# A change to a kernel

A Trainium2 kernel in Tile. Each change is traced through the code before it is run; then its result is given, and at the end why.

## The inputs

From the reference program:

~~~python
D_MODEL = 1024
BATCH = 1
SEQ = 512
DEPTH = 1
N_META = 16
D_FF = 2816
RET_HEADS = 4
RET_DK = 256
RET_DV = 512
RET_CHUNK = 128
ATT_HEADS = 8
ATT_DH = 128
IDX_HEADS = 8
IDX_DH = 64
TOPK_MAX = 256
DSA_QBLOCK = 32
ROPE_THETA = 10000.0
EPS = 1e-6
RET_QK = RET_HEADS * RET_DK
RET_V = RET_HEADS * RET_DV
ATT_W = ATT_HEADS * ATT_DH
IDX_Q = IDX_HEADS * IDX_DH
IN_SPLITS = (RET_QK, RET_QK, RET_V, RET_V, ATT_W, ATT_W, ATT_W, IDX_Q, IDX_DH, IDX_HEADS, D_MODEL, D_MODEL)
D_IN = sum(IN_SPLITS)
kernel_name = 'hybrid_retention_dsa_macaron'
_drawn_inputs = setup_inputs
def setup_inputs(seed: int = 0) -> dict:
    key = jax.random.key(seed)
    ks = jax.random.split(key, 16)
    f32 = jnp.float32
    def dense(k, fan_in, fan_out):
        return jax.random.normal(k, (DEPTH, fan_in, fan_out), f32) * fan_in ** -0.5
    def gain(k, shape):
        return 1.0 + 0.02 * jax.random.normal(k, shape, f32)
    return {
        'x': jax.random.normal(ks[0], (BATCH, SEQ, D_MODEL), f32),
        'meta_tokens': jax.random.normal(ks[1], (N_META, D_MODEL), f32),
        'ffn1_norm': gain(ks[2], (DEPTH, D_MODEL)),
        'ffn1_w_gate': dense(ks[3], D_MODEL, D_FF),
        'ffn1_w_up': dense(ks[4], D_MODEL, D_FF),
        'ffn1_w_down': dense(ks[5], D_FF, D_MODEL),
        'mix_norm': gain(ks[6], (DEPTH, D_MODEL)),
        'w_in': dense(ks[7], D_MODEL, D_IN),
        'w_ret_out': dense(ks[8], RET_V, D_MODEL),
        'w_att_out': dense(ks[9], ATT_W, D_MODEL),
        'w_mix_out': dense(ks[10], D_MODEL, D_MODEL),
        'ffn2_norm': gain(ks[11], (DEPTH, D_MODEL)),
        'ffn2_w_gate': dense(ks[12], D_MODEL, D_FF),
        'ffn2_w_up': dense(ks[13], D_MODEL, D_FF),
        'ffn2_w_down': dense(ks[14], D_FF, D_MODEL),
        'final_norm': gain(ks[15], (D_MODEL,)),
    }
def setup_inputs(seed=0):
    import zlib
    import numpy as np
    out = dict(_drawn_inputs(seed))
    spreads = {}
    factors = {'ffn1_norm': 5.001, 'mix_norm': 3.563, 'ffn2_norm': 7.467, 'final_norm': 2.86}
    for name, (base, spread) in spreads.items():
        noise = np.random.default_rng([zlib.crc32(name.encode()), seed]).standard_normal(out[name].shape)
        drawn = base * np.exp(spread * noise) if base else spread * noise
        out[name] = __import__('jax').numpy.asarray(drawn.astype(out[name].dtype))
    for name, factor in factors.items():
        out[name] = (out[name] * factor).astype(out[name].dtype)
    return out
~~~

## The kernel

This version passes the check below. Parts that the changes do not touch are left out, as marked.

~~~python
import math
from contextlib import ExitStack
import numpy as np
import concourse.bass as bass
import concourse.tile as tile
from concourse import mybir
from concourse.masks import make_identity
from concourse._compat import with_exitstack
F32 = mybir.dt.float32
F32R = mybir.dt.float32r
AF = mybir.ActivationFunctionType
ALU = mybir.AluOpType
PSUM = bass.MemoryType.PSUM
DRAM = bass.MemoryType.DRAM
P = 128
D = 1024
KD = D // P
S = 512
NM = 16
T = S + NM
TX = 576
WPAD = 64
# ... lines 23 to 40 left out
KQ = [0, 112, 240, 256, 496]
UB = 240
# ... lines 43 to 68 left out
def kernel_body(ctx: ExitStack, tc: tile.TileContext, x, meta, g1, wg1, wu1, wd1, gm,
# ... lines 70 to 77 left out
    def pool(name, bufs=1, space=None, side=None):
# ... lines 79 to 81 left out
        return tc.tile_pool(name=name, bufs=bufs, reuse_waits="tile", **kw)
    cpool = ctx.enter_context(tc.tile_pool(name="cpool", bufs=1))
    xpool = ctx.enter_context(tc.tile_pool(name="xpool", bufs=1))
    wpool = ctx.enter_context(tc.tile_pool(name="wpool", bufs=2))
    dpool = ctx.enter_context(tc.tile_pool(name="dpool", bufs=1, space=DRAM))
# ... lines 87 to 95 left out
    def split(src, hi, lo, eng=nc.vector):
        nc.scalar.activation(hi, src, AF.Copy)
        eng.tensor_tensor(lo, src, hi.bitcast(F32), ALU.subtract)
    def split_gain(src, gain, hi, lo):
        ins = nc.scalar.activation(hi, src, AF.Identity, scale=gain)
        nc.vector.scalar_tensor_tensor(lo, src, gain, hi.bitcast(F32), ALU.mult, ALU.subtract)
        return ins
    w_at = [8]
    def load_w(src, nk, n):
        raw = wpool.tile([P, 2048], F32, tag="raw", name="raw", bufs=2)
# ... lines 106 to 108 left out
    def split_w(v, eng=nc.vector):
        nk, n = v.shape[1], v.shape[2]
        hi = wpool.tile([P, 1024 + WPAD], F32R, tag="whi", name="whi", bufs=3)[:, w_at[0] :]
        lo = wpool.tile([P, 1024 + WPAD], F32R, tag="wlo", name="wlo", bufs=3)[:, w_at[0] :]
        hv = hi[:, : nk * n].rearrange("p (k c) -> p k c", k=nk)
        lv = lo[:, : nk * n].rearrange("p (k c) -> p k c", k=nk)
        split(v, hv, lv, eng)
        return hv, lv
    def mm3(outs, w, xs, nk, first=True, last=True, onto=False, between=()):
        wh, wl = w
        for k in range(nk):
# ... lines 120 to 123 left out
            for i, (a, b) in enumerate(((wh, xh), (wh, xl), (wl, xh))):
                for o, sl in outs:
                    nc.tensor.matmul(o, a[:, k, :], b[:, sl], start=first and k == 0 and i == 0,
# ... lines 127 to 143 left out
    def new_x(k, at=0):
# ... lines 145 to 157 left out
    def tmp():
        if tp.get("make"):
            return tp["make"]()
        return tp["pool"].tile([P, T], F32, tag="tmp", name="tmp", bufs=tp["bufs"])
    def folded(ssum, f, t, n=S):
# ... lines 163 to 165 left out
        nc.vector.tensor_tensor(ssum[up, :n], ssum[up, :n], t[up], ALU.add)
# ... lines 167 to 180 left out
    def rstd_of(col, n, dim, dst, sp, psum, tail, apart=False):
        nb = -(-n // P)
        ms = sp.tile([P, 5], F32, tag="ms", name="ms", bufs=2)
        nc.vector.tensor_scalar(ms[:, :nb], col[:, :nb], 1.0 / dim, EPS, ALU.mult, ALU.add)
# ... lines 185 to 216 left out
    def add_square(h, ssum, first, tpool, n=T, bufs=2, eng=nc.gpsimd):
        if first:
            nc.scalar.activation(ssum[:, :n], h, AF.Square)
        else:
            sq = tpool.tile([P, wide(n)], F32, tag="sq", name="sq", bufs=bufs)
            nc.scalar.activation(sq[:, :n], h, AF.Square)
            eng.tensor_tensor(ssum[:, :n], ssum[:, :n], sq[:, :n], ALU.add)
# ... lines 224 to 238 left out
    nc.gpsimd.memset(xlast, 0.0)
    def new_ident2(p):
        tp["ident2"] = p.tile([P, P // 2], F32, tag="ident2", name="ident2")
        nc.gpsimd.tensor_tensor(tp["ident2"], ident[:, : P // 2], ident[:, P // 2 :], ALU.add)
    def in_two(src, hi, lo):
# ... lines 244 to 280 stand in the diff
        def __init__(self, n, width, wg, wu):
            self.n, self.th, self.width, self.wg, self.wu = n, n // 2, width, wg, wu
            self.one, self.two = slice(0, n // 2), slice(n // 2, n)
            self.hid, self.xn, self.ts, self.behind = {}, [], {}, []
        def wsum(self):
            return self.sums.tile([P, 4 * self.n], F32, tag="wsum", name="wsum", bufs=2)
        def room(self, name):
            return self.rooms.tile([P, 4, self.th], F32, tag=name, name=name, bufs=2)
# ... lines 289 to 297 left out
        def hidden(self, f, src, which=(0, 1)):
# ... lines 299 to 305 left out
            return in_two(src, *(hid[f, 2] if len(which) == 2 else hid[f + which[0]]))
        def spare(self, c, name):
            return self.hidp.tile([P, 2, self.width], F32, tag=f"h{c}2", name=name)[:, :, : self.n]
        def gate_of(self, src, t, norm):
            nc.vector.tensor_tensor(t, src, norm, ALU.mult)
            nc.scalar.activation(t, t, AF.Silu)
            nc.vector.tensor_tensor(t, t, norm, ALU.mult)
            return t
# ... lines 314 to 318 left out
        def new_scaled(self):
            self.xn.append(self.wsum().rearrange("p (k t) -> p k t", k=4))
# ... lines 321 to 325 left out
        def add_t(self, n, a, b):
            self.ts[n] = self.room(("g", "st")[n % 2 == 0])
            nc.vector.tensor_tensor(self.ts[n], a, b, ALU.subtract)
        def split_t(self, n):
            split(self.ts[n], *self.tsum(n))
# ... lines 331 to 333 left out
        def moving(self, name):
# ... lines 335 to 337 left out
            k0, sl = {"B11": (0, self.one), "B21": (4, self.one), "B22": (4, self.two)}[name]
            return lambda k: tuple(t[:, sl] for t in xs(k + k0))
# ... lines 340 to 343 left out
        def seven(self, src_w, f, take, soon=False):
            d, th = {}, self.th
            c1, c2 = slice(0, P), slice(P, 2 * P)
            def product(ps, w, j, name, first):
                mm3([(ps[:, :th], slice(0, th))], [t[:, j : j + 4, :] for t in w], self.moving(name), 4, first, True, not first)
            def copy(name, ps):
                d[name] = self.rooms.tile([P, th], F32, tag=name, name=name, bufs=2)
                nc.scalar.activation(d[name], ps[:, :th], AF.Copy)
            def pre1():
                d["raw"] = load_w(src_w[:, f * P : (f + 2) * P], KD, 2 * P)
            def pre2():
                raw = d["raw"]
                s = d["s"] = self.wsum()[:, : 16 * P].rearrange("p (a k c) -> p a k c", a=4, k=4)
                nc.vector.tensor_tensor(s[:, 1], raw[:, :4, c2], raw[:, 4:, c2], ALU.add)
# ... lines 358 to 362 left out
            def run1(w, lower):
                d["X"], d["Z"], d["Y"] = (self.bank(f"psq{c}") for c in "XZY")
                product(d["X"], w, 0, "B11", True)
                copy("p1", d["X"])
                lower()
                product(d["Z"], w, 4, "B21", True)
                take(0, d["Z"], d["p1"])
                self.catch_up()
            def run2(w, lower):
                product(d["X"], w, 0, "T2", False)
                copy("u2", d["X"])
                lower()
                product(d["Y"], w, 4, "T1", True)
                copy("p5", d["Y"])
            def run3(w, lower):
                product(d["X"], w, 0, "T3", False)
                take(3, d["X"], d["p5"])
                lower()
                self.next_sum4()
                product(d["Y"], w, 4, "B22", False)
                take(1, d["Y"], d["u2"])
            def run4(w, lower):
                product(d["X"], w, 0, "T4", False)
                if not soon:
                    lower()
                take(2, d["X"], None)
# ... lines 389 to 394 left out
        def pair_steps(self, f, soon):
            d, th = {}, self.th
            def take_gate(i, ps, other):
                if i == 0:
                    d["g"], d["st"] = self.room("g"), self.room("st")
                g, st = d["g"], d["st"]
                if other is not None:
                    nc.vector.tensor_tensor(g[:, i], ps[:, :th], other, ALU.add)
# ... lines 403 to 408 left out
            def take_up(i, ps, other):
                if i == 0:
                    d["u"] = self.room("g")
                u, st = d["u"], d["st"]
                tiles = u.rearrange("p (a b) t -> p a (b t)", a=2)
                if other is not None:
                    nc.vector.tensor_tensor(u[:, i], ps[:, :th], other, ALU.add)
# ... lines 416 to 437 left out
    if True:
# ... lines 439 to 465 left out
        half = (slice(0, D // 2), slice(D // 2, D))
        xt = [st_pool.tile([n, D], F32, tag=f"xt{b}", name=f"xt{b}") for b, (_, n) in enumerate(bounds)]
# ... lines 468 to 477 left out
        first_raw = [wpool.tile([P, 2048], F32, tag="raw", name="raw", bufs=2)[:, : KD * P]
                     .rearrange("p (k c) -> p k c", k=KD) for _ in range(2)]
        lo, hi = slice(0, 4), slice(4, 8)
        for cs, ks in zip(half, (lo, hi)):
# ... lines 482 to 485 left out
        for b in range(2, 5):
            load_x(b, slice(0, D))
# ... lines 488 to 514 left out
        def new_w():
            return [wpool.tile([P, 1024 + WPAD], F32R, tag=n, name=n, bufs=3)[:, w_at[0] : w_at[0] + 1024]
                    .rearrange("p (k c) -> p k c", k=KD) for n in ("whi", "wlo")]
# ... lines 518 to 533 left out
        junk = st_pool.tile([P, D], F32, tag="junk", name="junk")
        with tc.manual_schedule(engines={mybir.EngineType.PE, mybir.EngineType.Activation, mybir.EngineType.DVE}):
# ... lines 536 to 544 left out
            first = [turned(0, (0, 2)), turned(0, (1, 3))]
            taken(first[0], 0)
            taken(first[1], 0)
            weights(0, lo)
# ... lines 549 to 551 left out
            first += [turned(0, (4, 6)), turned(0, (5, 7))]
            gate_part(0, 0, (0, 1), (2,))
            taken(first[0], 1)
            taken(first[1], 1)
            gate_part(0, 0, (2,))
            gate_part(0, 0, (3,))
            weights(0, hi)
            keep_busy(2)
            taken(first[2], 0)
            taken(first[3], 0)
# ... lines 562 to 564 left out
            kept(first[0], True)
            for k in range(6):
                gate_part(1, 0, (k,), (0, 1))
            taken(first[2], 1)
            taken(first[3], 1)
            kept(first[1], True)
# ... lines 571 to 575 left out
            kept(first[2], False)
            taken(second[0], 0)
            kept(second[0], False)
            kept(first[3], True)
# ... lines 580 to 612 left out
            norm = rstd_of(sums, T, D, R, fp, lambda: psr, 0)
# ... lines 614 to 633 left out
        with tc.manual_schedule(engines=BUSY):
# ... lines 635 to 648 left out
            ts = s1.spare("h", "t")
# ... lines 650 to 667 left out
            ts = s1.spare("h", "t")
# ... lines 669 to 679 left out
        def down(f0, nf, taken_by):
            raws = {}
            steps = []
            for c in range(KD):
# ... lines 684 to 688 left out
                def run(w, lower, c=c):
# ... lines 690 to 707 left out
        steps = down(0, 4, keep_sums)
# ... lines 709 to 717 left out
        first, second = slice(0, 2 * P), slice(2 * P, 4 * P)
# ... lines 719 to 728 left out
        def room(name):
# ... lines 730 to 736 left out
        loads = {0: 2, 2: 2, 4: 1, 5: 2, 7: 2}
# ... lines 738 to 755 left out
        ts = {}
# ... lines 757 to 767 left out
        def early_step(i):
# ... lines 769 to 773 left out
            def run(w, lower):
# ... lines 775 to 858 left out
        class Values:
# ... lines 860 to 909 left out
            def steps(self, nxt, beside):
# ... lines 911 to 913 left out
                def step(i):
# ... lines 915 to 919 left out
                    def run(w, lower):
# ... lines 921 to 925 left out
                            d["Z"] = [sm_tile("psvZ") for _ in range(2)]
# ... lines 927 to 942 left out
                                nc.vector.tensor_tensor(r, d["Z"][t].rearrange("p (c d) -> p c d", c=4), r, ALU.add)
# ... lines 944 to 960 left out
        def gate_step(c0, i):
# ... lines 962 to 964 left out
            def run(w, lower):
# ... lines 966 to 978 left out
        pipe = steps_through(steps)
# ... lines 980 to 1017 left out
    w_at[0] = 0
# ... lines 1019 to 1024 left out
    def rope_swap(ps, cos, sin, half, n, eng=nc.gpsimd):
        a, b = tmp(), tmp()
        av, bv = a[:, :n], b[:, :n]
        for r in range(0, P, 2 * half):
            lo, hi = slice(r, r + half), slice(r + half, r + 2 * half)
# ... lines 1030 to 1080 left out
    def split_values(raw, parts, apart=False):
        src, (hi, lo) = raw[:, 2:4], (p[:, 2:4, :] for p in parts)
        split(raw[:, :2], *(p[:, :2, :] for p in parts))
        nc.scalar.activation(hi, src, AF.Copy)
        late = lambda: nc.vector.tensor_tensor(lo, src, hi.bitcast(F32), ALU.subtract)
# ... lines 1086 to 1097 left out
        at = [32 * i for i in range(1, 3) if order[i] == "h"][0]
        nc.scalar.activation(t[at : at + NM], src, AF.Copy)
        at = 32 * order.index("l")
# ... lines 1101 to 1118 left out
    if True:
# ... lines 1120 to 1130 left out
            heads[0]["raw"] = [rt.tile([P, S], F32, tag="to", name="vraw", bufs=4) for _ in range(4)]
# ... lines 1132 to 1142 left out
        def index_queries(i):
            late = slice(P, S)
# ... lines 1145 to 1206 left out
        def decayed(h):
# ... lines 1208 to 1210 left out
            for kb in range(5):
# ... lines 1212 to 1220 left out
                u0 = UB + NM + KQ[kb] - kb * P
# ... lines 1222 to 1244 left out
            t = rt.tile([P, S], F32, tag="to", name="to", bufs=4)
# ... lines 1246 to 1289 left out
        def tiles(key, src, c0, n, nk=KD, width=P):
# ... lines 1291 to 1301 left out
        def pair():
            next(picks["pairs"], None)
        def proj(name, sl, between, behind):
            def run(w, lower):
# ... lines 1306 to 1317 left out
        def gates_of(h):
# ... lines 1319 to 1348 left out
                    picks["steps"] = select_steps()
# ... lines 1350 to 1365 left out
            if h == 0:
                run0 = runs[0]
                def first(w, lower):
# ... lines 1369 to 1380 left out
        def queries_keys(h):
# ... lines 1382 to 1400 left out
            def k0(ps):
# ... lines 1402 to 1414 left out
            inside = ((2, pair), (4, pair), (6, pair)) if h == 1 else ()
            return (steps_of(tiles(("rq", h), w_in, OFF_RQ + h * DK, 2), [proj("psrq", REAL, ((5, pair),) if h == 1 else (), q0), proj("psrq", REAL, (), q1)])
                    + steps_of(tiles(("rk", h), w_in, OFF_RK + h * DK, 2), [proj("psrk", None, (), k0), proj("psrk", None, inside, k1)]))
        def outputs(h, beside):
            def step(i):
                def run(w, lower):
                    if h == 0 and i == 0:
                        ixs.close()
                        ap = mx["acc"] = accs.enter_context(pool("acc", 1, side="right"))
                        acc_r.extend(ap.tile([P, S], F32, tag=f"accr{c}", name=f"accr{c}") for c in range(KD))
# ... lines 1425 to 1435 left out
                    for j in range(2):
# ... lines 1437 to 1445 left out
                        else:
                            TT(a, ps, a, ALU.add)
# ... lines 1448 to 1450 left out
                return run
# ... lines 1452 to 1488 left out
        with tc.manual_schedule(engines=BUSY):
            for _ in range(4):
                next(pipe)
# ... lines 1492 to 1518 left out
        with tc.manual_schedule(engines=BUSY):
            for _ in pipe:
# ... lines 1521 to 1523 left out
        raw = vr["raw"]
# ... lines 1525 to 1542 left out
    with pool("ao") as ao:
        vo = [ao.tile([P, AH, S], F32R, tag=f"vo{i}", name="vo") for i in range(2)]
        ao_parts = [(vo[0][:, c, :], vo[1][:, c, :]) for c in range(AH)]
        with pool("at") as at:
# ... lines 1547 to 1556 left out
            land = [at.tile([P, S - q0], F32, tag=f"land{kb}", name=f"land{kb}") for kb, q0 in enumerate(Q0)]
            land.append(at.tile([NM, NM], F32, tag="land4", name="land4"))
# ... lines 1559 to 1584 left out
            def score(j, q, k):
# ... lines 1586 to 1598 left out
                nc.vector.tensor_tensor_reduce(s[:, :n], sv, bias[j], 1.0, MARK, ALU.add,
# ... lines 1600 to 1612 left out
            def turn(h):
                for j in (2, 1, 0, 3):
                    m = min(-(-(NM + P * (j + 1)) // 32), 16)
                    nc.vector.transpose(cross[:, :m, j, :], prob[j][:, : 32 * m].rearrange("p (b k) -> p b k", k=32))
                nc.vector.transpose(crosst, prob[3][:, S : S + 32])
                d = pd[h % 2]
                for a in range(4):
                    nc.gpsimd.dma_start(d.rearrange("(b i) a c -> a i b c", i=32)[a],
                                        cross[32 * a : 32 * a + 32].rearrange("p b j c -> p b (j c)"))
                nc.gpsimd.dma_start(land[4], crosst[96 : 96 + NM, NM:])
            def turned(h):
                for kb, q0 in enumerate(Q0):
                    nc.sync.dma_start(land[kb].rearrange("p (a c) -> p a c", a=4),
                                      pd[h % 2, kb * P : (kb + 1) * P, :, q0 // 4 :])
            def turned_parts():
                parts = []
                for kb, q0 in enumerate(Q0):
                    ph, pl = part_tiles(kb, S - q0)
                    split(land[kb], ph, pl)
                    parts.append((ph, pl))
                split_rows(land[4], tp["p"][:, :NM], "hlh")
                return parts
            def weigh_turned(h, parts, v):
# ... lines 1636 to 1645 left out
                split(*(t.rearrange(f"p ({o}) -> p a j c", a=4, j=4) for o, t in zip(("a j c", "j a c", "j a c"), (ps, *ao_parts[h]))))
# ... lines 1647 to 1688 left out
            for h in range(AH):
# ... lines 1690 to 1709 left out
                if h == 1:
                    vrs.close()
                    crp = crs.enter_context(pool("cross", 1, side="right"))
                    cross = crp.tile([P, 16, 4, 32], F32, tag="cross", name="cross")
                    for j in range(3):
                        nc.gpsimd.memset(cross[:, 4 * j + 5 :, j, :], 0.0)
                if 0 < h and more:
                    turn(h)
# ... lines 1718 to 1728 left out
        mgp = mgs.enter_context(pool("mgp", 1, side="right"))
        mg = []
        def mo_raw(c):
            def pre():
                if c % 2 == 0:
# ... lines 1734 to 1740 stand in the diff
            tp.update(pool=ou, bufs=3)
            sa = []
            n_left = ga.at
            while ga.at < ga.n:
                sa.append(gate_a(sm_tile("psga")))
            cols = Cols(w_ao, 0, KD)
            for c in range(KD):
# ... lines 1748 to 1756 left out
                nc.vector.tensor_tensor(t, t, acc_r[c], ALU.add)
                if c > 5:
                    next(pipe)
                    next(pipe)
# ... lines 1761 to 1765 left out
    hTok = [hpool.tile([P, D], F32, tag=f"hTok{b}", name=f"hTok{b}") for b in range(4)]
# ... lines 1767 to 1774 left out
    late, f2 = [], {}
    def catch_up():
        now, late[:] = late[:], []
        for do in now:
            do()
    def to_tokens(c, hc):
        half, j = divmod(c, 4)
        for g in range(2):
            t = hTok[2 * half + g]
            nc.vector.transpose(t.rearrange("p (b j i) -> p b j i", j=4, i=32)[:, :, j, :],
                                hc[:, g * 2 * P : (g + 1) * 2 * P].rearrange("p (b i) -> p b i", i=32))
            if j == 3:
                for a in range(4):
                    nc.gpsimd.dma_start(hx[g * 2 * P : (g + 1) * 2 * P, half, a].rearrange("(b q) e -> q b e", q=32),
# ... lines 1789 to 1791 left out
        where, tag = ((omp, "hc0"), (omp, "hc1"), (bp, "caus"), (bp, "score3"))[c % 4]
        hcs[c] = where.tile([P, S], F32, tag=tag, name="hc")
        nc.gpsimd.dma_start(hcs[c], hd[c])
    hts = dpool.tile([2, 2, 4 * P, 4, 64], F32, name="hts")
# ... lines 1796 to 1803 stand in the diff
            self.order = self.FIRST if self.first else self.LATER
        def load(self, n):
            src, r0 = (wg2, wu2)[int(n[0]) - 1], (int(n[1]) - 1) * 4 * P
            t = self.q[n] = places.tile([P, 4, S], F32, tag=f"w{n}", name=f"w{n}")[:, :, : self.n]
# ... lines 1808 to 1810 left out
        def wsum(self, n, j):
            q = self.q
            if n == 1 and j == 0:
                q["s"] = places.tile([P, 4, S], F32, tag="ws", name="ws")[:, :, : self.n]
            o, a, b, op = {1: ("s", "21", "22", ALU.add), 2: ("11", "s", "11", ALU.subtract),
                           3: ("21", *(("22", "11"), ("11", "21"))[self.first], ALU.subtract), 4: ("12", "12", "11", ALU.subtract)}[n]
            TT(*(q[t][:, j : j + 2] for t in (o, a, b)), op)
        def tokens(self, name, k, t):
            ts = slice(t * P, (t + 1) * P)
            if name[0] == "T" and name != "T1":
                return [p[:, int(name[1]) - 2, k, ts] for p in f2["tt"]]
# ... lines 1822 to 1828 stand in the diff
            t = f2["rooms"].tile([P, 1024], F32, tag=f"r{c}", name=name)
            self.room[c] = t.rearrange("p (t c) -> p t c", t=2)[:, :, : self.n]
            return self.room[c]
        def copy(self, c, name, bank):
            nc.scalar.activation(self.new_room(c, name), self.d[bank], AF.Copy)
        def add(self, c, bank):
            TT(self.room[c], self.d[bank], self.room[c], ALU.add)
        def silu(self, c, half):
            t = self.room[c]
            for i in range(2):
                nc.scalar.activation(t[:, i], t[:, i], AF.Silu, scale=rcol[:, 2 * half + i : 2 * half + i + 1])
# ... lines 1840 to 1864 stand in the diff
        def steps(self, posts):
            def step(i):
                n, name, bank_ = self.order[i // 2]
                j, onto = i % 2 * 2, bank_ in [p[2] for p in self.order[: i // 2]]
                def run(w, lower):
                    if i == 0 and self.first:
# ... lines 1871 to 1874 left out
                    for t in range(2):
# ... lines 1876 to 1878 left out
                                nc.tensor.matmul(ps[:, t], a, b[:, k, :], start=not onto and j + k + m == 0,
                                                 stop=j + k == 3 and m == 2, skip_group_check=onto)
                        if t == 0:
                            lower()
# ... lines 1883 to 1889 stand in the diff
    def enter():
        oms.close()
        mgs.close()
        accs.close()
        sel.close()
        mixps.close()
        f2["ps"] = ctx.enter_context(pool("f2ps", 1, PSUM))
        f2["rooms"] = ctx.enter_context(pool("rooms2", 1))
        f2["h4"] = ctx.enter_context(pool("h4", 1))
        f2["later"] = ExitStack()
        tt = f2["later"].enter_context(pool("tt2", 1))
        f2["tt"] = [tt.tile([P, 3, 4, 2 * P], F32R, tag=f"t{c}", name=f"t{c}") for c in "hl"]
    ts1 = RR[:, :1024].rearrange("p (k t) -> p k t", k=4)
    tsum = {}
    def first_t(k):
# ... lines 1905 to 1911 stand in the diff
            TT(tsum[2], xn[1][:, :, two], ts1, ALU.subtract)
        elif n == 3:
            TT(tsum[3], xn[1][:, :, two], xn[0][:, :, two], ALU.subtract)
        else:
            TT(tsum[2], xn[1][:, :, one], tsum[2], ALU.subtract)
    def split_t(n):
        late.append(in_two(tsum[2 if n == 4 else n], *(t[:, n - 2] for t in f2["tt"])))
    def squares(b):
        nc.scalar.activation(RR[:, :1024], hTok[b], AF.Square, accum_out=tok[:, b : b + 1])
    def token_norm():
        nc.vector.tensor_scalar(tok[:, 8:12], tok[:, :4], 1.0 / D, EPS, ALU.mult, ALU.add)
        nc.gpsimd.tensor_tensor(rcol, tok[:, 8:12], mhalf[:, :4], ALU.pow)
    def fetch_tokens():
        for b in range(4):
            nc.gpsimd.dma_start(hTok[b], hx[b * P : (b + 1) * P].rearrange("t h a e -> t (h a e)"))
    beside_mo = {
        0: (lambda: u0.load("21"),), 1: (lambda: u0.load("22"),),
        2: (lambda: u0.load("11"), lambda: u0.wsum(1, 0)),
        3: (lambda: u0.load("12"), lambda: u0.wsum(1, 2)),
# ... lines 1931 to 1937 stand in the diff
        mm3([(ps, slice(0, S))], w, lambda k: mg[k], KD)
        lower()
        catch_up()
        hc, xc = hcs.pop(c), xn[c // 4][:, c % 4, :]
        TT(hc, ps, hc, ALU.add)
        nc.scalar.activation(xc, hc, AF.Identity, scale=gains[:, 2, c : c + 1])
        sl = one if c < 4 else slice(0, S)
        low = in_two(xc[:, sl], *(t[:, sl] for t in new_x(c)))
# ... lines 1946 to 1955 left out
    def in_order(b, c, ps):
        t = hTok[b][:, c * S : (c + 1) * S]
        o = home[b, c] = free.pop()
        for a in range(4):
            view = [x.rearrange("p (j a i) -> p a j i", a=4, i=32)[:, a] for x in (o, ps)]
            STT(view[0], view[1], 0.5, t[:, a * P : (a + 1) * P].rearrange("p (j i) -> p j i", i=32), ALU.mult, ALU.add)
        free.append(t)
    def add_sums(b, c, ps, q=slice(0, S)):
# ... lines 1964 to 1966 left out
        STT(t, ps, 0.5, t, ALU.mult, ALU.add)
    def products(parts, u, b, k, w, j, first, last):
        h, l = u.stationary(k, b)
        for i, (a, m) in enumerate(((h, w[0]), (h, w[1]), (l, w[0]))):
# ... lines 1971 to 1977 stand in the diff
            t = f2["ps"].tile([P, 1024], F32, tag=t, name="psd")
            banks += [t[:, :S], t[:, S:]]
        return banks
# ... lines 1981 to 1993 stand in the diff
            if k0 == 0 and first:
                banks.extend(new_down(("d0", "d1") if b3 == wide else ("x", "z")))
            for b in range(4):
                o, sl = (banks[b], wide) if b < 3 or b3 == wide else (banks[b][:, b3], b3)
                for k in range(2):
                    products([(o, sl)], u, b, k0 + k, w, k, first and k0 + k == 0, last and k0 + k == u.nf - 1)
# ... lines 2000 to 2002 left out
            if parts:
                f2["kept"] = w
            for do in posts:
                do()
            if last and k0 == u.nf - 2:
# ... lines 2008 to 2014 left out
                else:
                    late.append(take)
        return (pre, lambda: d["raw"], run, 0) + ((parts,) if parts else ())
    fin = {}
    def finish(b, c):
# ... lines 2020 to 2024 left out
        if c == 0:
            nc.vector.tensor_scalar(sums[:, b, 0:1], sums[:, b, 0:1], 1.0 / D, EPS, ALU.mult, ALU.add)
            return None
        ms = p.tile([P, 2], F32, tag="fms", name="fms", bufs=4)
        nc.vector.tensor_scalar(ms[:, 0:1], sums[:, b, 1:2], 1.0 / D, sums[:, b, 0:1], ALU.mult, ALU.add)
# ... lines 2030 to 2040 left out
    def h4_tile(c):
        return f2["h4"].tile([P, 2, S], F32R, tag=f"h{c}", name=f"h{c}")
    def posts_of(u):
        i = u.i
        nxt = units[i + 1] if i + 1 < len(units) else None
        prev = units[i - 1] if i else None
        at = {j: [] for j in range(14)}
        def put(j, *do):
# ... lines 2049 to 2069 stand in the diff
            put(b, lambda: late.append(prev.hidden(0)))
            put(4, lambda: u.wsum(3, 0))
            put(5, lambda: u.copy("B", "u2", "X"), lambda: u.wsum(3, 2))
            put(6, lambda: u.wsum(4, 0))
# ... lines 2074 to 2091 stand in the diff
        for j, s in enumerate(wo[i]):
            steps.append(s)
            if j in places_:
                steps.append(places_[j])
    def four(u, posts):
        banks = ([], [])
# ... lines 2098 to 2111 stand in the diff
        u5.new_hidden(hid_tile)
        late.append(u5.hidden(1))
    steps.append(down(u4, 0, 0, c0, last=False, posts=(second_half,)))
    steps.append(down(u4, 1, 0, c1, last=False, posts=(lambda: u5.hidden(0)(),), parts=kept_parts, b3=slice(0, S // 2)))
    steps.append(down(u5, 0, 0, c0, first=False))
    steps.append(down(u5, 0, 2, c0, first=False, taken_by=finish))
    with tc.manual_schedule(engines=BUSY):
        for _ in range(n_units):
            next(pipe)
    f2["later"].close()
    fp = fin["p"] = ctx.enter_context(pool("f2"))
    fin["gfb"] = fp.tile([P, D], F32, tag="gfb", name="gfb")
    nc.scalar.dma_start(fin["gfb"], gf.partition_broadcast(P))
    fin["sums"] = fp.tile([P, 4, 16], F32, tag="sums", name="sums")
    fin["hg"] = [fp.tile([P, D], F32, tag=f"hg{b}", name=f"hg{b}") for b in range(4)]
    with tc.manual_schedule(engines=BUSY):
        for _ in pipe:
            pass
    raw = load_w(wd2[u5.f0 * P : (u5.f0 + 4) * P, S:], 4, 512)
    ws = [split_w(raw[:, i : i + 2, :]) for i in (0, 2)]
    with tc.manual_schedule(engines=BUSY):
        part = slice(0, S // 2)
        ends = [(c1[b], wide) for b in range(3)] + [(c1[3][:, part], part)]
        for b, end in enumerate(ends):
            for k in range(4):
                products([end], u5, b, k, ws[k // 2], k % 2, False, k == 3)
        part = slice(S // 2, S)
        ends.append((new_down(("d0",))[0][:, : S // 2], part))
        for k in range(2):
            products(ends[4:], u4, 3, k, f2["kept"], k, k == 0, False)
        for k in range(4):
            products(ends[4:], u5, 3, k, ws[k // 2], k % 2, False, k == 3)
# ... lines 2144 to 2151 left out
        for i, (ps, q) in enumerate(ends[3:]):
# ... lines 2153 to 2158 left out
            if i == 0:
                nc.vector.tensor_scalar(sums[:, 3, 0:1], sums[:, 3, 1:2], 1.0 / D, sums[:, 3, 0:1], ALU.mult, ALU.add)
        ms = fp.tile([P, 2], F32, tag="fms", name="fms", bufs=4)
        nc.vector.tensor_scalar(ms[:, 0:1], sums[:, 3, 2:3], 1.0 / D, sums[:, 3, 0:1], ALU.mult, ALU.add)
# ... lines 2163 to 2169 left out
def kernel(**inputs):
# ... lines 2171 to 2176 left out
    for name, a in given.items():
        arrays[f"in_{name}_dram"] = a
        args.append(nc.dram_tensor(f"in_{name}_dram", a.shape, mybir.dt.from_np(a.dtype), kind="ExternalInput").ap())
    for i, (shape, dtype) in enumerate(_OUTS):
        dt = mybir.dt.from_np(np.dtype(dtype))
        args.append(nc.dram_tensor(f"out_{i}_dram", shape, dt, kind="ExternalOutput").ap())
# ... lines 2183 to 2186 left out
~~~

## The check

Each version is built for the chip and then run in the instruction-level simulator with its race detector on. The run must end, and the outputs must be finite and agree with the reference within bounds. A version can fail by a data race, a semaphore race, a deadlock, NaN or inf, wrong values, a read of memory that it has not written, or a refusal by the build. The simulator fills memory that was never written with NaN and refuses most reads of bytes that still belong to an earlier tile. Tile gives a tile its slot at its first write; tiles of one tag take their slots in the order in which the code first writes them, while other ready work may be reordered; a deadlock over slots is found when the kernel is built.

## Change 1, to the kernel above

~~~diff
--- before.py
+++ after.py
@@ -244,37 +244,39 @@
         nc.scalar.activation(hi, src, AF.Copy)
         return lambda: nc.vector.tensor_tensor(lo, src, hi.bitcast(F32), ALU.subtract)
     BUSY = {mybir.EngineType.PE, mybir.EngineType.Activation, mybir.EngineType.DVE}
-    def steps_through(steps):
-        ws = {}
+    def steps_through(steps, lead=lambda i: 2):
+        ws, at = {}, {"upper": 2, "lower": 2}
         def pre(i):
             if i < len(steps):
                 steps[i][0]()
         def upper(i):
-            if i < len(steps):
-                v = steps[i][1]()
-                n, c = v.shape[1:]
-                at = (*steps[i], w_at[0])[3]
-                if len(steps[i]) > 4:
-                    hi, lo = steps[i][4]()
-                else:
-                    hi, lo = (wpool.tile([P, 1024 + WPAD], F32R, tag=t, name=t, bufs=3)[:, at : at + n * c]
-                              .rearrange("p (k c) -> p k c", k=n) for t in ("whi", "wlo"))
-                ws[i] = (hi, lo, in_two(v, hi, lo))
-        def lower(i):
-            if i < len(steps):
-                ws[i][2]()
+            v = steps[i][1]()
+            n, c = v.shape[1:]
+            at_ = (*steps[i], w_at[0])[3]
+            if len(steps[i]) > 4:
+                hi, lo = steps[i][4](n, c)
+            else:
+                hi, lo = (wpool.tile([P, 1024 + WPAD], F32R, tag=t, name=t, bufs=3)[:, at_ : at_ + n * c]
+                          .rearrange("p (k c) -> p k c", k=n) for t in ("whi", "wlo"))
+            ws[i] = (hi, lo, in_two(v, hi, lo))
+        def lowers():
+            while at["lower"] < at["upper"]:
+                ws[at["lower"]][2]()
+                at["lower"] += 1
         for i in range(4):
             pre(i)
         for i in range(2):
             upper(i)
             yield
-            lower(i)
+            ws[i][2]()
             yield
         i = 0
         while i < len(steps):
             pre(i + 4)
-            upper(i + 2)
-            steps[i][2](ws.pop(i)[:2], lambda: lower(i + 2))
+            while at["upper"] <= min(i + lead(i), len(steps) - 1):
+                upper(at["upper"])
+                at["upper"] += 1
+            steps[i][2](ws.pop(i)[:2], lowers)
             yield
             i += 1
     class Sevens:
@@ -1734,7 +1736,8 @@
                     raws["mo", c] = load_w(w_mo[:, c * P : (c + 2) * P], KD, 2 * P)
             return pre, lambda: raws["mo", c // 2 * 2][:, :, c % 2 * P : (c % 2 + 1) * P]
         steps = []
-        pipe = steps_through(steps)
+        lead_from, lead_to = KD, []
+        pipe = steps_through(steps, lambda i: 3 if i >= lead_from and (not lead_to or i < lead_to[0]) else 2)
         steps += [(*mo_raw(c), lambda w, lower, c=c: mo_run[0](c, w, lower)) for c in range(KD)]
         mo_run = []
         with pool("ou") as ou:
@@ -1796,8 +1799,8 @@
     class Rows:
         LATER = [("11", "B11", "X"), ("12", "B21", "Z"), ("11", "T2", "X"), ("s", "T1", "Y"),
                  ("21", "T3", "X"), ("12", "B22", "Y"), ("22", "T4", "X")]
-        FIRST = [("11", "B11", "X"), ("12", "B21", "Z"), ("12", "B22", "V"), ("11", "T2", "X"),
-                 ("s", "T1", "Y"), ("21", "T3", "X"), ("22", "T4", "X")]
+        FIRST = [("11", "B11", "X"), ("12", "B21", "Z"), ("s", "T1", "Y"), ("11", "T2", "X"),
+                 ("12", "B22", "Y"), ("21", "T3", "X"), ("22", "T4", "X")]
         def __init__(self, i, f0, nf):
             self.i, self.f0, self.nf, self.n = i, f0, nf, nf * P
             self.first, self.q, self.d, self.room = i == 0, {}, {}, {}
@@ -1822,7 +1825,7 @@
             late_half = name in ("T1", "B22")
             return [p[:, late_half * 2 * P :][:, ts] for p in xs(k + 4 * (name[1] == "2" and name[0] == "B"))]
         def bank(self, name):
-            tag = {"X": ("x", "d0")[self.first], "V": "d1"}.get(name, "z")
+            tag = {"X": ("x", "d0")[self.first], "Y": ("z", "d1")[self.first]}.get(name, "z")
             t = f2["ps"].tile([P, 1024], F32, tag=tag, name=f"psq{name}")
             self.d[name] = t.rearrange("p (t c) -> p t c", t=2)[:, :, : self.n]
         def new_room(self, c, name):
@@ -1840,25 +1843,26 @@
         def gated(self, c, up, gate, half):
             for i in range(2):
                 STT(self.room[c][:, i], up[:, i], rcol[:, 2 * half + i : 2 * half + i + 1], gate[:, i], ALU.mult, ALU.mult)
-        def turn(self, c, to, land, half):
+        def turn(self, c, to, half):
             src = self.room[c]
-            n = 2 * self.n
-            cross = f2["rooms"].tile([P, 1024], F32, tag=f"r{to}", name="cross")[:, :n].rearrange("p (b c t) -> p b c t", t=2, c=32)
+            cross = f2["rooms"].tile([P, 1024], F32, tag=f"r{to}", name="cross")[:, : 2 * self.n].rearrange("p (b c t) -> p b c t", t=2, c=32)
             for t in range(2):
                 nc.vector.transpose(cross[:, :, :, t], src[:, t].rearrange("p (b k) -> p b k", k=32))
             d = hts[self.i % 2, half, : self.n]
             for a in range(4):
                 nc.gpsimd.dma_start(d.rearrange("(b i) a e -> a i b e", i=32)[a],
                                     cross[32 * a : 32 * a + 32].rearrange("p b c t -> p b (c t)"))
-            t = f2["rooms"].tile([P, 1024], F32, tag=f"r{land}", name="land")[:, :n].rearrange("p (k e) -> p k e", k=self.nf)
+        def fetch(self, land, half):
+            d = hts[self.i % 2, half, : self.n]
+            t = f2["rooms"].tile([P, 1024], F32, tag=f"r{land}", name="land")[:, : 2 * self.n].rearrange("p (k e) -> p k e", k=self.nf)
             self.d["land", half] = t
-            nc.gpsimd.dma_start(t, d.rearrange("(k p) a e -> p k (a e)", p=P))
+            nc.sync.dma_start(t, d.rearrange("(k p) a e -> p k (a e)", p=P))
         def new_hidden(self, make):
             self.hid = [make(c) for c in "hl"]
         def hidden(self, half):
             sl = slice(half * 2 * P, (half + 1) * 2 * P)
             views = [t.rearrange(o, t=2) for t, o in zip((self.d.pop(("land", half)), *(h[:, : self.nf, sl] for h in self.hid)),
-                                                         ("p k (q t) -> p k q t", "p k (t q) -> p k q t", "p k (t q) -> p k q t"))]
+                                                         ("p k (q t) -> p k t q", "p k (t q) -> p k t q", "p k (t q) -> p k t q"))]
             return in_two(*views)
         def stationary(self, k, b):
             return [h[:, k, b * P : (b + 1) * P] for h in self.hid]
@@ -1883,7 +1887,7 @@
                             catch_up()
                     for do in posts.get(i, ()):
                         do()
-                return (lambda: None, lambda: self.q[n][:, j : j + 2], run)
+                return (lambda: None, lambda: self.q[n][:, j : j + 2], run, 0)
             return [step(i) for i in range(14)]
     units = [Rows(i, f0, nf) for i, (f0, nf) in enumerate(((0, 4), (4, 4), (8, 4), (12, 4), (16, 2), (18, 4)))]
     u0 = units[0]
@@ -1905,7 +1909,7 @@
         low = in_two(ts1[:, k], *(t[:, two] for t in xs(k)))
         late.append(low)
     def new_t(n):
-        t = f2["rooms"].tile([P, 1024], F32, tag="rD" if n == 2 else "rC", name=f"ts{n}") if n < 4 else None
+        t = f2["rooms"].tile([P, 1024], F32, tag="rD" if n == 2 else "rB", name=f"ts{n}") if n < 4 else None
         if n < 4:
             tsum[n] = t.rearrange("p (k t) -> p k t", k=4)
         if n == 2:
@@ -1931,7 +1935,7 @@
         4: (lambda: TT(ts1, xn[0][:, :, two], xn[0][:, :, one], ALU.subtract), lambda: first_t(0), lambda: first_t(1)),
         5: (lambda: first_t(2), lambda: first_t(3), lambda: u0.wsum(3, 0)),
         6: (lambda: u0.wsum(3, 2),),
-        7: (lambda: u0.wsum(2, 0), lambda: u0.wsum(2, 2), fetch_tokens),
+        7: (fetch_tokens,),
     }
     def mo_tile(c, w, lower):
         ps = sm_tile("psmo")
@@ -1971,7 +1975,7 @@
             for ps, cs in parts:
                 nc.tensor.matmul(ps, a, m[:, j, cs], start=first and i == 0, stop=last and i == 2)
     wide = slice(0, S)
-    down_raw = []
+    down_raw, last_raw = [], []
     def new_down(names):
         banks = []
         for t in names:
@@ -1981,13 +1985,12 @@
     def down(u, c, k0, banks, first=True, last=True, posts=(), taken_by=None, parts=None, b3=wide):
         d = {}
         def pre():
-            if len(down_raw) % 2 == 0:
-                d["t"] = wpool.tile([P, 2048], F32, tag="raw", name="raw", bufs=2).rearrange("p (k c) -> p k c", k=4)
-                down_raw.append(d["t"])
-                d["raw"] = d["t"][:, :2]
-            else:
-                d["raw"] = down_raw[-1][:, 2:]
-                down_raw.append(None)
+            held = down_raw if u.i < 5 else last_raw
+            if not held:
+                t = wpool.tile([P, 2048], F32, tag="raw", name="raw", bufs=2).rearrange("p (h k c) -> p h k c", h=2, k=2)
+                held.extend(t[:, i] for i in range(2))
+            held.append(held.pop(0))
+            d["raw"] = held[-1]
             rows = slice((u.f0 + k0) * P, (u.f0 + k0 + 2) * P)
             nc.sync.dma_start(d["raw"], wd2[rows, c * S : (c + 1) * S].rearrange("(k p) c -> p k c", p=P))
         def run(w, lower):
@@ -2049,21 +2052,21 @@
             at[j] += do
         gate_of = lambda c, half: lambda: u.silu(c, half)
         if u.first:
-            put(0, lambda: u.wsum(4, 0))
-            put(1, lambda: u.copy("A", "p1", "X"), lambda: u.wsum(4, 2))
+            put(0, lambda: u.wsum(2, 0))
+            put(1, lambda: u.copy("A", "p1", "X"), lambda: u.wsum(2, 2))
             put(2, lambda: new_t(2))
             put(3, lambda: split_t(2), lambda: u.add("A", "Z"))
-            put(4, lambda: new_t(3))
-            put(5, lambda: split_t(3), lambda: squares(0), lambda: squares(1))
-            put(6, lambda: new_t(4), lambda: squares(2), lambda: squares(3), token_norm)
-            put(7, lambda: u.copy("B", "u2", "X"), lambda: split_t(4), gate_of("A", 0))
-            put(9, lambda: u.copy("C", "p5", "Y"), lambda: u.add("B", "Y"), lambda: u.add("B", "V"), gate_of("B", 1))
+            put(4, lambda: u.wsum(4, 0))
+            put(5, lambda: u.copy("C", "p5", "Y"), lambda: u.wsum(4, 2), lambda: new_t(3), lambda: squares(0))
+            put(6, lambda: split_t(3), lambda: squares(1), lambda: new_t(4), lambda: squares(2))
+            put(7, lambda: u.copy("B", "u2", "X"), lambda: split_t(4), lambda: squares(3), token_norm)
+            put(8, gate_of("A", 0))
+            put(9, lambda: u.add("B", "Y"), gate_of("B", 1))
             put(11, lambda: u.add("C", "X"))
-            loads = {6: "11", 8: "12", 9: "21", 11: "22"}
+            loads = {5: "11", 7: "12", 8: "21", 10: "22"}
         else:
             make = h4_tile if prev.nf == 2 else hid_tile
-            a, b = (1, 3) if u.nf == 4 else (2, 4)
-            put(0, lambda: u.wsum(2, 0))
+            a, b = (2, 4) if u.nf == 4 else (4, 6)
             put(a, lambda: prev.new_hidden(make), lambda: late.append(prev.hidden(1)))
             put(1, lambda: u.copy("A", "p1", "X"), lambda: u.wsum(2, 2))
             put(3, lambda: u.add("A", "Z"), gate_of("A", 0))
@@ -2074,18 +2077,20 @@
             put(7, lambda: u.copy("C", "p5", "Y"), lambda: u.wsum(4, 2))
             put(9, lambda: u.add("C", "X"))
             put(11, lambda: u.add("B", "Y"), gate_of("B", 1))
-            loads = {4: "11", 7: "21", 9: "12", 11: "22"}
-        put(12, lambda: u.gated("C", u.room["C"], u.room["B"], 1), lambda: u.turn("C", "D", "C", 1))
-        put(13, lambda: u.gated("A", u.d["X"], u.room["A"], 0), lambda: late.append(lambda: u.turn("A", "B", "D", 0)))
+            loads = {3: "11", 7: "21", 9: "12", 11: "22"}
+        put(12, lambda: u.gated("C", u.room["C"], u.room["B"], 1), lambda: u.turn("C", "D", 1), lambda: u.fetch("C", 1))
+        put(13, lambda: u.gated("A", u.d["X"], u.room["A"], 0), lambda: late.append(turn_rest))
+        def turn_rest():
+            u.turn("A", "B", 0)
+            u.fetch("D", 0)
         if nxt:
             for j, n in loads.items():
                 put(j, lambda n=n: nxt.load(n))
         if u.first:
-            late_sums = [lambda: nxt.wsum(1, 0), lambda: nxt.wsum(1, 2)]
-            put(13, lambda: late.extend(late_sums))
+            put(13, lambda: late.extend(sums_of(nxt)))
         return at
     def sums_of(u):
-        return (lambda: u.wsum(1, 0), lambda: u.wsum(1, 2))
+        return (lambda: u.wsum(1, 0), lambda: u.wsum(1, 2), lambda: u.wsum(2, 0))
     wo = [u.steps(posts_of(u)) for u in units]
     steps += wo[0]
     def woven(i, places_):
@@ -2098,14 +2103,22 @@
         return [down(u, c, k0, banks[c], posts=p) for (c, k0), p in zip(((0, 0), (0, 2), (1, 0), (1, 2)), posts)]
     for i in (1, 2, 3):
         d = four(units[i - 1], ((), (), (), sums_of(units[i + 1])))
-        woven(i, dict(zip((4, 7, 10, 13), d)))
+        woven(i, dict(zip((7, 9, 11, 13), d)))
     d = four(units[3], ((), sums_of(units[5]), (), ()))
-    woven(4, {6: d[0], 13: d[1]})
+    woven(4, {8: d[0], 13: d[1]})
     woven(5, {6: d[2], 13: d[3]})
     n_units = len(steps)
+    pair = []
+    def other_parts(n, c):
+        if not pair:
+            pair.extend(wpool.tile([P, 2048], F32R, tag="raw", name="wpair", bufs=2).rearrange("p (h c) -> p h c", h=2)[:, i] for i in range(2))
+        return [t[:, : n * c].rearrange("p (k c) -> p k c", k=n) for t in pair]
+    for i in range(lead_from + 3, n_units - 2, 4):
+        steps[i] = (*steps[i], other_parts)
+        lead_to[:] = [i]
     u4, u5 = units[4:]
     c0, c1 = [], []
-    def kept_parts():
+    def kept_parts(n, c):
         t = places.tile([P, 4, S], F32R, tag="w11", name="kept")
         return t[:, 0:2], t[:, 2:4]
     def second_half():
~~~

### Trace

1. The hunks, in order.
 - `steps_through`: a `lead` function, counters `at["upper"]` and `at["lower"]`, `lowers()` for all pending low parts, and `steps[i][4](n, c)`.
 - `pipe`: `lead_from = KD = 8`, `lead_to` list, lead 3 between them.
 - `Rows.FIRST` reordered; bank "V" dropped, first unit's "Y" on tag `d1`.
 - `turn` split into `turn` and `fetch`, with the fetch on `nc.sync`; `hidden` views iterate `t q`.
 - Rows steps get 0 as fourth item; `new_t(3)` on `rB`; `wsum(2, ...)` leaves `beside_mo`.
 - `down.pre`: one `raw` tile whose two halves rotate (`down_raw`), another for unit 5 (`last_raw`).
 - `posts_of`: new places for sums, loads, hidden parts; `sums_of` adds `wsum(2, 0)`.
 - Woven places change; `other_parts` puts every fourth step's weights in a `raw` tile; `kept_parts(n, c)`.

2. Step indices. `steps` starts with 8 mo steps (0 to 7), then `wo[0]`, 14 steps (8 to 21). `woven(1..3)` adds 14 + 4 = 18 each: 22 to 39, 40 to 57, 58 to 75. `woven(4)` adds 16: 76 to 91. `woven(5)` adds 16: 92 to 107. So `n_units` = 108. Then 108 and 109 are `down(u4, ...)`, and 110 and 111 are `down(u5, ...)`. `range(11, 106, 4)` runs 11, 15, ..., 103, so `lead_to` ends as `[103]`.

3. Do the `whi`/`wlo` slots (bufs=3) hold with lead 3? At step 8 the while splits 10 and 11, so 8 to 11 are live; 11 goes to `other_parts`, which leaves three. Every window of four up to 102..105 holds exactly one index of 11 + 4m (103 for the last). At step 12 `upper(15)` rewrites the pair after step 11's matmuls have been issued, and Tile orders the write behind them. This closes on `for i in range(lead_from + 3, n_units - 2, 4)`.

4. The `raw` tag (bufs=2). Mo tiles are allocated first. The pair is first written at step 8, after `upper(7)` at step 5 read the last mo tile. `down_raw` comes at the first down's pre and `last_raw` at step 106 (pre of 110). The pair's last use is step 103, so its slot can go to `last_raw`. The final `load_w` then takes the slot of `down_raw`, whose last reader is the split for 109. No slot cycle appears.

5. First unit order. Banks go X, Z, Y, X, Y, X, X. T1 in Y is copied to C at post 5; B22 then accumulates onto Y (`onto` true), and `u.add("B", "Y")` at post 9 adds T1 + B22, the same sum as the old Y and V. `wsum(2, 0)` at post 0 writes "11" after its split for steps 0 and 1; T2 at step 6 is split at step 3. `wsum(4, ...)` at posts 4 and 5 precedes the splits of steps 8 and 9, made at 5 and 6. `new_t(3)` in `rB` is written at post 5, read by `split_t(3)` and its late low part in step 7, before `copy("B", ...)` at post 7.

6. Later units. For units 2 to 5, `wsum(2, 0)` in `sums_of` runs in a woven unit's last down (place 13). The next unit's step 0 comes one step later and was split two or three steps earlier, so B11 still sees the old "11". `loads` for "22" at post 11: with lead 3 the split of inner step 13 is issued before that post even with a down after place 11. The load of "11" at post 3 writes a new tile of tag `w11`, so it must wait for `wsum(4, 2)` at post 7. Which queue carries it is in a left-out line, so nothing is concluded from it.

7. `hidden` applies `p k t q` to both the landing tile and the outputs, so source element (q, t) still meets destination (t, q). Only iteration order changes. `fetch` reads `hts` written by `turn`; both go through a Tile-tracked DRAM tile, so the move to another queue leaves the dependency in place.

8. Now the rotating halves. `held.append(held.pop(0))` with `d["raw"] = held[-1]` gives t0, t1, t0, t1, ... by order of pre. Is each half split before it is loaded again? Downs of units 0 to 2: twelve, numbers 0 to 11. In woven units 1 to 3 their offsets are 8, 11, 14, 17 (places 7, 9, 11, 13). Number n's pre is at its index minus 4; number n-2 lies at least 6 earlier there, so its own step is already run. These trips close.

9. The last trips. Unit 3's four downs are numbers 12 to 15: 12 at 76 + 9 = 85, 13 at 91, 14 at 92 + 7 = 99, 15 at 107. Then `down(u4, 0, 0)` is number 16 at 108, and `down(u4, 1, 0)` is number 17 at 109. Both are under `u.i < 5`, so they use `down_raw`. Halves: 14 is t0, 15 is t1, 16 is t0, 17 is t1. Number 16's pre at step 104 reuses t0, long after 99 was split. Number 17's pre is at step 105 and reuses t1, which holds the weights for step 107.

10. When is 107 split? At step 102 `lead` is 3 and splits 105. At 103, `i < lead_to[0]` is 103 < 103, false, so lead is 2: limit 105, nothing. At 104 the limit is 106. At 105 the limit is 107. Within step 105 the code is `pre(i + 4)` first, that is `pre(109)`, and only then `upper(at["upper"])`, that is `upper(107)`. So the order written is: DMA of 107's rows into t1 (step 103), DMA of 109's rows into t1 (step 105), then the split reading t1 for 107.

11. Does anything save it? `steps[107][1]` is `lambda: d["raw"]`, the same view of t1, with no copy. Tile's tracking follows program order: it orders the second DMA after the first and the split after the second, so there is no race and no stale-slot refusal, the half belonging to one live tile. Lead 3 at step 104 would have split 107 in time; the switch at 103 removes that. Before the change, 108 and 109 drew a fresh `raw` tile, distinct from 107's.

12. Effect. Step 107 is `down(units[3], 1, 2)`: hidden rows of blocks 14 and 15 against columns 512 to 1023. It multiplies them by `wd2` rows of blocks 16 and 17, the weights of `u4`. That replaces 256 of 2816 rows' contribution by unrelated random weights in half of the output columns, on every token. All data are finite and initialised. The error goes through `STT(t, ps, 0.5, t, ...)` into the tokens and the final norm, and is far above rounding.

13. Weighing. The slot and bank changes close on the printed lines; the loads' queue order is the only unseen point, and it is merely possible. The overwritten half of `down_raw` at step 105 is certain on every schedule, since it is fixed by trace order. The forecast is a run that ends with finite but wrong outputs in columns 512 to 1023.

Verdict before the run: it gives wrong values (chance of passing: 4 in 100).

### Result

The version deadlocked.

~~~text
DeadlockException: Deadlock detected!
Tile raw_12162 (needed by I-12163, InstDMACopy from kernel.py::1995) is waiting for a slot of tag 'raw' (without tag= or offset=, a tile's tag is its name) of pool 'wpool' (bufs=2); all of that tag's slots are held by wpair_11771, wpair_11772.
Tile w11_12159 (needed by I-12160, InstDMACopy from kernel.py::1813) is waiting for a slot of tag 'w11' (without tag= or offset=, a tile's tag is its name) of pool 'places2' (bufs=1); all of that tag's slots are held by w11_11905.
Tile w12_12303 (needed by I-12304, InstDMACopy from kernel.py::1813) is waiting for a slot of tag 'w12' (without tag= or offset=, a tile's tag is its name) of pool 'places2' (bufs=1); all of that tag's slots are held by w12_11951.
Tile w21_12238 (needed by I-12239, InstDMACopy from kernel.py::1813) is waiting for a slot of tag 'w21' (without tag= or offset=, a tile's tag is its name) of pool 'places2' (bufs=1); all of that tag's slots are held by w21_11971.
Tile w22_12386 (needed by I-12387, InstDMACopy from kernel.py::1813) is waiting for a slot of tag 'w22' (without tag= or offset=, a tile's tag is its name) of pool 'places2' (bufs=1); all of that tag's slots are held by w22_12009.
If the tiles on a line above must be live at the same time, raise bufs= for their tag or give some of them another tag.
  line 2196, in kernel: with tile.TileContext(nc) as tc:
~~~

## Trying a fix

`wpair_11771` and `wpair_11772` hold both slots of `raw`; `raw_12162`, for the DMA in `down`'s `pre`, finds none. In `other_parts` the `wpool.tile` call is the element expression of the generator passed to `pair.extend`, so `range(2)` calls it twice. Both tiles are rewritten up to step 103, behind the split of the first down (step 30). ACT follows its manual order, so later splits and the last readers of the `w11` to `w22` tiles never come: those four lines are consequences. A repair can call once and slice twice. Trace steps 9 to 11 hold too: `pre(109)` overwrites the half of 107 before its split. Giving 107 the pair extends lead 3 through 106, splitting 107 at 104 within three `whi` slots.

~~~diff
--- before.py
+++ after.py
@@ -2112,7 +2112,8 @@
     def other_parts(n, c):
         if not pair:
-            pair.extend(wpool.tile([P, 2048], F32R, tag="raw", name="wpair", bufs=2).rearrange("p (h c) -> p h c", h=2)[:, i] for i in range(2))
+            both = wpool.tile([P, 2048], F32R, tag="raw", name="wpair", bufs=2).rearrange("p (h c) -> p h c", h=2)
+            pair.extend(both[:, i] for i in range(2))
         return [t[:, : n * c].rearrange("p (k c) -> p k c", k=n) for t in pair]
-    for i in range(lead_from + 3, n_units - 2, 4):
+    for i in range(lead_from + 3, n_units, 4):
         steps[i] = (*steps[i], other_parts)
         lead_to[:] = [i]
~~~

One pair leaves one `raw` slot for `down_raw`. Index 107 joins the pair, so 104 to 107 need only three `whi` and `wlo` tiles, and its split precedes `pre(109)`. The new risk is `last_raw`: its DMA, written at step 106, waits for the matmuls of step 107, but its first split comes at step 108. `kept_parts` is now first written at step 106, after the readers of `w11`. The unprinted load queue remains a moderate risk. Chance of passing: 80 in 100.

The patched version passed the check.

The build now finds an order, and the outputs agree, so one `wpair` tile cures the deadlock (the patched version was not run on a chip). The two hunks were tried together, so the need for the range hunk rests on the recount. Nothing of the change is taken back. The try says that the first `last_raw` load waits for the matmuls of step 107, but that does not follow: the load needs only one free slot, and the last reads of `down_raw`, the two parts of the split for 109, are written in step 106. Moving only the `upper` calls before `pre(i + 4)` in `steps_through` would not mend the second fault, since the low part of 107 reads the same half and is written later, inside `steps[i][2]`.

## Why change 1 failed

The rule on slots comes from the message: a tile that needs a slot waits while live tiles hold every slot of its tag. The count of two comes from the code. Before the change no split weights lived in `raw`; the tag carried only loads, each read by its own splits, so its slots came free as the steps advanced.

The second fault, which the deadlock hid, has another rule. Tile orders accesses to one live tile as the code writes them, so a load written before the split of the old weights replaces them, with no race to report. Before the change every second down took a new `raw` tile, so the weights of 109 never landed in the tile of 107.

On a chip. The build stops while the instructions are being ordered, so no program exists and nothing reaches a chip.

The trace in hindsight. Step 4 went wrong. It closed with "No slot cycle appears" after treating the pair as a single tile whose "slot can go to `last_raw`"; step 1 likewise has the weights "in a `raw` tile". Neither expanded the generator in `other_parts` for `i` = 0 and 1.

The nearby `held.extend(t[:, i] for i in range(2))` shows the contrast: there `t` is made outside the generator.

The second fault, of steps 9 to 12, recounts correctly from the code. It was not run, since the build stopped earlier, so step 13's forecast of a run that ends was false. Its statement that the slot changes "close on the printed lines" was false too, since it rests on step 4. The patched version does not have the second fault: its range reaches 107, whose split is made at step 104, before `pre(109)`.

To carry over. When a change takes a tile inside a generator or comprehension, count how often the `tile()` call runs, and compare the tiles kept alive together with the tag's `bufs` and with the next tile of that tag that must be written before their last use.
